# A change to a kernel

A Trainium2 kernel in raw Bass. Each change is traced through the code before it is run; then its result is given, and at the end why.

## The inputs

From the reference program:

~~~python
D_MODEL = 1024
BATCH = 1
SEQ = 256
DEPTH = 2
CHUNK = 64
Q_BLOCK = 128
N_A_LAYERS = DEPTH // 2
N_B_LAYERS = DEPTH - N_A_LAYERS
RWKV_HEAD = 64
RWKV_HEADS = D_MODEL // RWKV_HEAD
DECAY_LORA = 64
ICLR_LORA = 64
GATE_LORA = 160
LNX_EPS = 64e-5
MLA_HEADS = 16
QK_NOPE = 64
QK_ROPE = 32
V_HEAD = 64
Q_LORA = 384
KV_LORA = 256
ROPE_THETA = 10000.0
NEG_INF = -1e30
D_FF = 2816
CONV_W = 3
NORM_EPS = 1e-6
ROPE_THETA_2 = 500000.0
ROPE_FRACTION = 4
N_MIXERS = 2
DIFF_HEAD_DIM = 64
DIFF_HEADS = D_MODEL // (2 * DIFF_HEAD_DIM)
DIFF_V_DIM = 2 * DIFF_HEAD_DIM
DSA_HEAD_DIM = 64
DSA_HEADS = D_MODEL // DSA_HEAD_DIM
DSA_Q_RANK = D_MODEL // 4
IDX_HEADS = 8
IDX_DIM = 64
TOPK_MAX = 256
D_FF_2 = 4 * D_MODEL
N_DIFF_LAYERS = (DEPTH + 1) // 2
N_DSA_LAYERS = DEPTH // 2
_drawn_inputs = setup_inputs
def setup_inputs(seed=0):
    out = dict(first_inputs(seed))
    for name, value in second_inputs(seed + 1).items():
        if name != "x":
            out[name + "_2"] = value
    return out
def setup_inputs(seed=0):
    import zlib
    import numpy as np
    out = dict(_drawn_inputs(seed))
    spreads = {}
    factors = {'ffn_conv_b': 4.873,
     'a_w1': 6.473,
     'a_w2': 6.807,
     'norm_mix_2': 4.338,
     'norm_mlp_2': 3.507,
     'diff_q_norm_2': 8.0,
     'diff_k_norm_2': 8.0,
     'diff_lam_q1_2': 4.913,
     'diff_lam_k1_2': 8.0,
     'diff_subln_2': 5.899,
     'dsa_cq_norm_2': 7.153,
     'dsa_q_norm_2': 8.0,
     'dsa_k_norm_2': 8.0}
    for name, (base, spread) in spreads.items():
        noise = np.random.default_rng([zlib.crc32(name.encode()), seed]).standard_normal(out[name].shape)
        drawn = base * np.exp(spread * noise) if base else spread * noise
        out[name] = __import__('jax').numpy.asarray(drawn.astype(out[name].dtype))
    for name, factor in factors.items():
        out[name] = (out[name] * factor).astype(out[name].dtype)
    return out
~~~

## The kernel

This version passes the check below. Parts that the changes do not touch are left out, as marked.

~~~python
from contextlib import ExitStack
import math
import numpy as np
import concourse.bass as bass
from concourse import mybir
F32 = mybir.dt.float32
F32R = mybir.dt.float32r
I32 = mybir.dt.int32
ALU = mybir.AluOpType
ACT = mybir.ActivationFunctionType
AX_X = mybir.AxisListType.X
P = 128
T = 256
NT = T // P
D = 1024
KT = D // P
# ... lines 17 to 52 left out
def offsets(table):
    at, out = 0, {}
# ... lines 55 to 58 left out
def program(nc, d, out_d):
    COL, NCOL = offsets(COLS)
    ROW, NROW = offsets(ROWS)
    CON, NCON = offsets(CONSTS)
    ctx = ExitStack()
    with ctx:
        place = {}
        free = [nc.sbuf_base + -nc.sbuf_base % 32]
        def sb(name, shape, dt=F32):
            place[name] = free[0]
            free[0] += 4 * math.prod(shape[1:]) + (-4 * math.prod(shape[1:])) % 32
            return nc.alloc_sbuf_tensor_at(name, shape, dt, offset=place[name])
        def over(name, base, at, shape, dt=F32R):
            return nc.alloc_sbuf_tensor_at(name, shape, dt, offset=place[base] + 4 * at)
        def sem(name):
            return ctx.enter_context(nc.semaphore(name))
        ps = ctx.enter_context(nc.psum_tensor("ps", [P, 8, 512], F32))
        ringA = sb("ringA", [P, 2, 4096])
        ringB = sb("ringB", [P, 2, 4096])
        x = sb("x", [P, NT, D])
        NAR = 21632
        arena = sb("arena", [P, NAR])
        hT = sb("hT", [P, KT, T])
        xn = sb("xn", [P, NT, D])
        cols = sb("cols", [P, NCOL])
        rows = sb("rows", [P, NROW])
        con = sb("con", [P, NCON])
        masks = sb("masks", [P, len(MASKS), CH])
        posi = sb("posi", [P, NT], I32)
# ... lines 88 to 93 stand in the diff
        Bl = over("Bl", "arena", 12288, [P, 2, 2048])
        hTx = over("hTx", "arena", 16384, [P, 2, NAR - 16384])
        hTl, hTh = (hTx[:, i, 0:KT * T].rearrange("p (k t) -> p k t", k=KT) for i in range(2))
        hidh = over("hidh", "arena", 18432, [P, 2, 512])
        hidl = over("hidl", "arena", 19456, [P, 2, 512])
# ... lines 99 to 104 left out
        def row(name):
            a, n = ROW[name]
            return rows[:, a:a + n]
# ... lines 108 to 114 left out
        class Carve:
            def __init__(self, at=0):
                self.at = at
            def __call__(self, n):
                a = self.at
                self.at += n
                assert self.at <= NAR, self.at
# ... lines 122 to 127 left out
        rows_in = sem("rows_in")
        picks_in = sem("picks_in")
        x_in = sem("x_in")
# ... lines 131 to 136 stand in the diff
        bl_rdy = sem("bl_rdy")
        b_used = sem("b_used")
# ... lines 139 to 144 left out
        rms_rdy = sem("rms_rdy")
# ... lines 146 to 151 left out
        m_rdy = sem("m_rdy")
        mg_rdy = sem("mg_rdy")
        msd_rdy = sem("msd_rdy")
        x_done = sem("x_done")
# ... lines 156 to 158 left out
        h_rdy = sem("h_rdy")
        hs_rdy = sem("hs_rdy")
        gate_rdy = sem("gate_rdy")
        half_rdy = sem("half_rdy")
# ... lines 163 to 184 left out
        uq = {n: sem("uq_" + n) for n in ["hi", "lo", "cl"]}
        hd_go = sem("hd_go")
        hd_rdy = sem("hd_rdy")
        pre = {n: sem("at_" + n) for n in
               ["tsm", "src",
# ... lines 190 to 193 left out
                "gt", "hq",
                "pt", "pte", "dq", "sm", "sme",
                "o", "ov",
# ... lines 197 to 203 stand in the diff
               "kvu", "rope"]}
        def kview(name, w):
# ... lines 206 to 210 left out
        a_at = {}
# ... lines 212 to 246 left out
        NCH = {"ffn0": 11, "ffn1": 11, "mlp0": 8, "mlp1": 8}
# ... lines 248 to 262 left out
        def in_job(w, c):
            at, name = (4, "din2") if w == "din" else (2, "sin2")
# ... lines 265 to 275 left out
        MI = {n: i for i, n in enumerate(["o0", "ffn0", "o1", "ffn1", "o2", "mlp0", "o3", "mlp1"])}
        SD = {n: i for i, n in enumerate(
            ["lnxc0", "lnxc1", "lnxc2", "lnxc3", "ckv", "cq", "dq", "dk", "scq", "kidx", "sq", "sk"])}
        MG = {MI["ffn0"]: 0, MI["ffn1"]: 1}
        NI = {n: i for i, n in enumerate(["n0", "nf0", "n1", "nf1", "n2", "nm0", "n3", "nm1"])}
        def x_at(mi, t, half=1):
            return 4 * mi + 2 * t + half + 1
        INST = ["ffn0", "ffn1", "mlp0", "mlp1"]
# ... lines 284 to 298 left out
        SPLIT, a_free = {}, []
# ... lines 300 to 317 left out
        S0 = {w: 2 * SPLIT[a_at[w]] for w in INST}
# ... lines 319 to 323 left out
        def a_half(w, slot, half):
            if w.startswith("ffn"):
                return ringA[:, slot, :].rearrange("p (k j n) -> p k j n", k=KT, j=2)[
                    :, :, :, half * P:(half + 1) * P]
            return ringA[:, slot, :].rearrange("p (k n) -> p k n", k=KT)[
                :, :, half * T:(half + 1) * T]
        def a_split(w, buf, half):
            if w.startswith("ffn"):
                return buf[:, half, :].rearrange("p (k j n) -> p k j n", k=KT, j=2)
            return buf[:, half, :].rearrange("p (k n) -> p k n", k=KT)
# ... lines 334 to 353 left out
        R = [ringB[:, i // 2, 2048 * (i % 2):2048 * (i % 2) + 2048] for i in range(4)]
# ... lines 355 to 414 left out
        c.at = 6528
# ... lines 416 to 426 left out
        c.at = 20480
# ... lines 428 to 441 left out
        a_kvd, a_qd, a_qu = a_at["kvd"] % 2, a_at["qd"] % 2, [(a_at["qu"] + s) % 2 for s in range(2)]
        MW = [(kvdh, ringA[:, a_kvd, 0:2304], ringAl[:, a_kvd, 0:2304]),
              (qdh, ringA[:, a_qd, 0:3072], ringAl[:, a_qd, 0:3072]),
              (kvuh[0], kvuf[:, 0:2048], kvul[:, 0:2048]),
              (kvuh[1], kvuf[:, 2048:4096], kvul[:, 2048:4096]),
              (quh[0], ringA[:, a_qu[0], 0:2304], ringAl[:, a_qu[0], 0:2304]),
              (quh[1], ringA[:, a_qu[1], 0:2304], ringAl[:, a_qu[1], 0:2304])]
# ... lines 449 to 451 left out
        c.at = 18432
# ... lines 453 to 475 left out
        c.at = 16384
# ... lines 477 to 507 left out
        for c_ in range(NCK):
# ... lines 509 to 536 left out
        def _(sp):
# ... lines 538 to 551 left out
            def ffn_loads(w, gate_up):
# ... lines 553 to 575 left out
                def step(ch, par):
# ... lines 577 to 585 left out
                    if gate_up:
                        wo, kk_ = d["ffn_w_out%d" % n], 1
                    else:
                        wo, kk_ = d["mlp_w2_%d" % (n - 2)], 2
                    dst = ringB[:, bp, 0:2048 * kk_].rearrange("p (j k n) -> p j k n", j=2, k=kk_)
# ... lines 591 to 633 left out
            for t, half, o0, o1 in ((0, 1, 0, D), (1, 0, 0, 512), (1, 1, 512, D)):
                sp.wait_ge(x_done, x_at(7, t, half))
                sp.dma_start(od[:, t, o0:o1], x[:, t, o0:o1]).then_inc(out_done, 16)
            sp.wait_ge(out_done, 48)
        @block.tensor
        def _(pe):
            mm = nc.tensor.matmul
            def wait_a(i):
                pe.wait_ge(a_loaded[i % 2], 32 * (i // 2 + 1))
            def turn16(name):
                if name in ("o1", "o3"):
                    pe.wait_ge(pre["ov"], {"o1": 16, "o3": 40}[name])
                for t in range(NT):
                    if name in XN:
                        pe.wait_ge(xn_rdy, 2 * XN[name] + t + 1)
                    for k in range(KT):
                        o = (k % 2) * T + t * P
                        dst = ps[:, tbank(name, k // 2), o:o + P]
                        if name in LATE:
                            if k == 0:
                                pe.wait_ge(x_done, x_at(NI[name] - 1, t, 1 - t))
                            elif t and k == KT // 2:
                                pe.wait_ge(x_done, x_at(NI[name] - 1, t))
                            last = nc.tensor.transpose(dst, x[:, t, k * P:(k + 1) * P], ident)
                        elif name in NI:
                            last = mm(dst, x[:, t, k * P:(k + 1) * P], diag[:, t, :],
                                      start=True, stop=True)
                            if t == 0 and k == KT - 1:
# ... lines 662 to 668 stand in the diff
                            last.then_inc(tp_rdy, 1)
            def turn_tokens():
                rdy = 2 * XN["o0"]
                for c in range(NCK):
                    pe.wait_ge(*((wk["gx"], 1), (xn_rdy, rdy + 1), (wk["gx"], 2), (xn_rdy, rdy + 2))[c])
                    for p in range(KT):
                        o = (p % 2) * T + c * CH
                        for i in range(2):
                            r = head_rows(i)
                            last = mm(ps[r, tbank("o0", p // 2), o:o + CH],
# ... lines 679 to 685 left out
            def keep(n, b):
                for _ in range(n):
                    mm(ps[:, b, 0:T], ident, con[:, 0:T], start=True, stop=True)
# ... lines 689 to 709 left out
            def split_slot(a, banks, name=None, done=None, between=None, inside=None):
                n = A[a][0][2]
                for half in range(2):
                    ks = range(4 * half, 4 * half + 4)
                    pe.wait_ge(ah_rdy, 2 * SPLIT[a] + half + 1)
                    def product(t, left, right, start=False, stop=False, ready=None, ks=ks):
                        for k in ks:
                            if ready is not None and name and t == 0 and k % 2 == 0:
                                pe.wait_ge(ready, 4 * TI[name] + k // 2 + 1)
                            ins = mm(ps[:, banks[t], 0:n], left[:, k, t * P:(t + 1) * P],
                                     right[:, half, (k % 4) * n:(k % 4) * n + n],
                                     start=(start and k == 0), stop=(stop and k == KT - 1))
                        return ins
# ... lines 723 to 754 left out
            def out_proj(n):
                a = a_at["wo%d" % n]
                mi = MI["o%d" % n]
# ... lines 758 to 764 left out
            def ffn(w, nf):
                n = INST.index(w)
                g0 = G0[w]
# ... lines 768 to 784 left out
                def first(ch, half, single=False):
                    if not isinstance(ch, int) or g0 + ch >= 1:
                        pe.wait_ge(h_rdy, ch * 2 + (2 * g0 + half - 1))
                    for j in range(2):
                        o = ps[:, 4 + 2 * half + j, :]
                        if j == 0:
                            pe.wait_ge(ah_rdy, ch * 2 + (S0[w] + half + 1))
# ... lines 792 to 799 left out
                        if j == 0:
                            pe.wait_ge(al_rdy, ch * 2 + (S0[w] + half + 1))
                        for k in range(KT):
                            last = mm(o[:, T:2 * T], Al[:, half, k * T + j * P:k * T + j * P + P],
                                      hTh[:, k, :], start=False, stop=(k == KT - 1))
# ... lines 805 to 810 stand in the diff
                    if first_one and MI[w]:
                        pe.wait_ge(x_done, x_at(MI[w] - 1, 1))
                    parts = ((hidh, Bh), (hidh, Bl), (hidl, Bh))
                    order = [(f, i, c_) for f in range(nf) for i in range(3) for c_ in range(2)]
                    for t in range(NT):
                        if last_one and t and nf == 2:
                            order = [(f, i, c_) for c_ in range(2) for f in range(nf)
                                     for i in range(3)]
                        for n, (f, i, c_) in enumerate(order):
                            hb, wb = parts[i]
                            o = f * D + c_ * 512
                            last = mm(ps[:, 2 * t + c_, :],
                                      hb[:, half, f * T + t * P:f * T + t * P + P],
                                      wb[:, half, o:o + 512],
                                      start=(first_one and f == 0 and i == 0),
                                      stop=(last_one and f == nf - 1 and i == 2))
                            if last_one and t and nf == 2 and n == 5:
                                last.then_inc(half_rdy, 1)
                        if last_one:
                            last.then_inc(m_rdy, 1)
                    if not last_one:
                        last.then_inc(b_used, 1)
                n_in = {"ffn0": "nf0", "ffn1": "nf1", "mlp0": "nm0", "mlp1": "nm1"}[w]
                first_of_all()
                first(0, 1)
                second(0, 0, first_one=True)
                def step(ch, par):
                    if isinstance(ch, int) and ch == 0:
                        return
# ... lines 840 to 848 stand in the diff
                    wait_a(a)
                b = job_bank(j)
# ... lines 851 to 1020 left out
            for u, name in ORDER:
                c, l = divmod(u, 2)
                L = lanes[l]
                b = lane_bank(u, name)
                MT, NB, AK = L["MT"][c % 2], L["NB"][c % 2], L["AK"][c % 2]
# ... lines 1026 to 1135 left out
                last.then_inc(dn["turn"], 1)
            def down(i, b0, w, hi, lo, hi_rdy, lo_rdy):
# ... lines 1138 to 1144 stand in the diff
                    left, right, rdy = part
                    if rdy is None:
                        if i == 1:
                            small_turn(0, m_ckvn, 2, 1)
                        pe.wait_ge(dn["lo"], i + 1)
# ... lines 1150 to 1247 left out
                out(heads - 1)
            keep(6, 7)
# ... lines 1250 to 1256 stand in the diff
                   [kvul[:, 0:2048], kvul[:, 2048:4096]], (1, 4))
                if s == 0:
# ... lines 1259 to 1265 stand in the diff
                if s == 0:
                    pe.wait_ge(job_out, J["kvu"][0] + 8)
# ... lines 1268 to 1416 left out
        def _(act):
            chain = [0]
            A_ = nc.scalar.activation
            def link(ins):
                chain[0] += 1
                ins.then_inc(act_c, 1)
                act.wait_ge(act_c, chain[0])
            eps = con[:, CON["eps"][0]:CON["eps"][0] + 1]
            eps_l = con[:, CON["eps"][0] + 1:CON["eps"][0] + 2]
            def root(name, out, in_, n, e):
                act.wait_ge(ss_rdy, SD[name] + 1)
                if e is None:
                    ins = A_(out, in_, ACT.Sqrt, scale=1.0 / n)
                else:
                    ins = A_(out, in_, ACT.Sqrt, bias=e, scale=1.0 / n)
                ins.then_inc(sd_rdy, 1)
# ... lines 1433 to 1436 left out
            def norm(name):
                n = NI[name]
                for t in range(NT):
                    if n:
                        act.wait_ge(x_done, x_at(n - 1, t))
                    else:
                        act.wait_ge(x_in, 16 * (t + 1))
                    link(A_(xn[:, t, :], x[:, t, :], ACT.Square, accum_out=st[:, t:t + 1]))
                    A_(st[:, 2 + t:3 + t], st[:, t:t + 1], ACT.Sqrt, bias=eps, scale=1.0 / D
                       ).then_inc(rms_rdy, 1)
            def late_norm(name):
                for t in range(NT):
                    act.wait_ge(x_done, x_at(NI[name] - 1, t))
                    ins = A_(xn[:, t, :] if LATE[name] else junk, x[:, t, :], ACT.Square,
                             accum_out=st[:, t:t + 1])
                    if LATE[name] == 0:
                        ins.then_inc(rms_rdy, 1)
                        act.wait_ge(rms_rdy, 2 * NI[name] + t + 1)
                if LATE[name]:
                    link(ins)
                    A_(st[:, 2:4], st[:, 0:2], ACT.Sqrt, bias=eps, scale=1.0 / D).then_inc(rms_rdy, 2)
            def scaled(dst, p, t):
                return A_(dst, p, ACT.Copy, scale=st[:, 4 + t:5 + t])
            def turned(name, gain, gain2=None):
                n = TI[name]
                for k in range(4, 8):
                    act.wait_ge(tp_rdy, 4 * n + k // 2 + 1)
                    src = ps[:, tbank(name, k // 2), (k % 2) * T:(k % 2) * T + T]
                    if gain2:
                        A_(hT2[:, k, :], src, ACT.Copy, scale=col(gain2, k))
                    if gain:
                        A_(hT[:, k, :], src, ACT.Copy, scale=col(gain, k)).then_inc(ha_rdy, 1)
                    else:
# ... lines 1470 to 1486 stand in the diff
                    last = f(ps[:, bank(j) if b is None else b, :])
                last.then_inc(job_out, 1)
            def turned_split(name, gain=None):
                n = TI[name]
                for b in range(4):
                    act.wait_ge(tp_rdy, 4 * n + b + 1)
                    if gain is None:
# ... lines 1494 to 1499 left out
            def round_slot(a, half):
                act.wait_ge(a_loaded[a % 2], 32 * (a // 2 + 1))
                n = 2 * SPLIT[a] + half
                if n >= 2:
                    act.wait_ge(*a_free[n - 2])
                nc.scalar.copy(k_half(Ah[:, half, :], a, 0), k_half(ringA[:, a % 2, :], a, half)
                               ).then_inc(ah_rdy, 1)
            def round_a(w, ch, par, half):
                a0, g0 = a_at[w], G0[w]
                ap = (a0 + par) % 2
                act.wait_ge(a_loaded[ap], ch * 16 + (32 * ((a0 + par) // 2 + 1) - 16 * par))
                if not isinstance(ch, int) or ch >= 1:
                    act.wait_ge(f1_rdy, ch * 2 + (2 * g0 + half - 1))
                nc.scalar.copy(a_split(w, Ah, half), a_half(w, ap, half)).then_inc(ah_rdy, 1)
            def round_b(w, ch, par, half):
                g0 = G0[w]
                bp, n = (g0 + par) % 2, b_len(w)
                act.wait_ge(b_loaded[bp], ch * 16 + (32 * ((g0 + par) // 2 + 1) - 16 * par))
                if not isinstance(ch, int) or ch >= 1:
                    act.wait_ge(b_used, b_used_at(w, ch + -1, half))
                nc.scalar.copy(Bh[:, half, 0:n], ringB[:, bp, half * n:(half + 1) * n]
                               ).then_inc(bh_rdy, 1)
            def ffn_start(w, half):
                act.wait_ge(*a_free[S0[w] + half - 2])
                round_a(w, 0, 0, half)
            def ffn(w, gelu, then=None, norm_name=None):
                g0 = G0[w]
# ... lines 1527 to 1620 left out
            for s in range(4):
                act.wait_ge(wk["az"], s + 1)
                for q in range(2):
                    last = A_(fm(aT)[:, 2 * s + q, :], ps[:, s, q * T:(q + 1) * T], ACT.Sigmoid,
                              bias=col("a0", 2 * s + q))
# ... lines 1626 to 1681 left out
            def gn_square(c):
                act.wait_ge(wk["cen"], c + 1)
                A_(dl, chunk(ytok, c), ACT.Square).then_inc(wk["sqr"], 1)
            def gn_root(c):
                root("lnxc%d" % c, gs_[:, 32 + 8 * c:40 + 8 * c], gs_[:, 8 * c:8 * c + 8], HD, eps_l)
            for u, name in ORDER:
# ... lines 1688 to 1690 left out
                L = lanes[l]
                dst = {"MT": L["MT"][c % 2], "rhs": L["R"], "y0": L["u0"],
                       "Y": chunk(ytok, c)[:, l * 256:l * 256 + 256]}[name]
                act.wait_ge(wk["mm"], PE_N[u, name])
                nc.scalar.copy(dst, ps[:, lane_bank(u, name), 0:256]).then_inc(wk["cpa"], 1)
# ... lines 1696 to 1706 left out
            round_slot(a_at["wo0"], 0)
            turned_split("o0")
# ... lines 1709 to 1717 stand in the diff
            prime(ACT.Sqrt)
            def round_m(i, rdy, n):
                act.wait_ge(rdy, n)
# ... lines 1721 to 1728 stand in the diff
                per = 2 if diff else 1
                u0, h0 = 16 * layer, [0, 16, 24][layer]
# ... lines 1731 to 1734 left out
                def squares(h):
                    act.wait_ge(pre["ov"], h0 + h + 1)
                    for t in range(NT):
                        o = (8 * t + h) * P
                        ins = A_(d_sq[:, o:o + P], xn[:, t, h * P:(h + 1) * P], ACT.Square,
                                 accum_out=st[:, 24 + 8 * t + h:25 + 8 * t + h])
                    return ins
                for u in range(16):
# ... lines 1743 to 1748 left out
                    A_(pr[:, i, 0:P], s_[:, (u0 + u) % 3, 0:P], ACT.Exp, bias=nm[:, 0:1],
                       scale=-1.0, accum_out=sm[:, 0:1])
                    A_(pr[:, i, P:384], s_[:, (u0 + u) % 3, P:384], ACT.Exp, bias=nm[:, 1:2],
                       scale=-1.0, accum_out=sm[:, 1:2]).then_inc(pre["e"], 1)
# ... lines 1753 to 1790 left out
            def latent(n, b0, dst, gain, kts):
                act.wait_ge(dn["turn"], n)
                for k in range(kts):
                    last = A_(dst[:, k, :], ps[:, b0 + k // 2, (k % 2) * T:(k % 2) * T + T], ACT.Copy,
                              scale=col(gain, k))
# ... lines 1796 to 1831 left out
                               ps[0:QD, turn_at(s), :]).then_inc(dn["qto"], 1)
            attend(0, m_soft)
# ... lines 1834 to 1847 stand in the diff
            act.wait_ge(rs_rdy, LATE["n2"])
            def diff_turned(n, b, *copies):
# ... lines 1850 to 1853 left out
            for s in range(5):
# ... lines 1855 to 1860 left out
                elif s == 4:
                    act.wait_ge(pre["src2"], 1)
                    A_(d_lam[:, 2:4], d_lam[:, 0:2], ACT.Exp).then_inc(pre["osd"], 1)
# ... lines 1864 to 1874 left out
            A_(st[:, 40:56], st[:, 24:40], ACT.Sqrt, bias=eps, scale=0.5 / HD).then_inc(pre["osd"], 1)
# ... lines 1876 to 1900 left out
            aside(1, 3, *[lambda p, k=k: A_(s_cqTh[:, k, :], p[:, k * T:(k + 1) * T], ACT.Copy,
                                            scale=col("cq_n", k)) for k in range(2)])
# ... lines 1903 to 1945 left out
        def _(pool):
            chain = [0]
            G = nc.gpsimd
            def link(ins):
                chain[0] += 1
                ins.then_inc(pool_c, 1)
                pool.wait_ge(pool_c, chain[0])
            def head_gains():
# ... lines 1954 to 1957 left out
                for i, name in enumerate(("dqk", "sqk")):
                    link(G.tensor_tensor(col(name, 0), col(name, 0), col(name, 1), ALU.mult))
                a = CON["turned"][0]
                for name in ("dqk", "sqk"):
                    ins = G.tensor_scalar(col(name, 0), col(name, 0), con[:, a:a + 1],
                                          con[:, a + 1:a + 2], ALU.mult, ALU.add)
                ins.then_inc(pre["gt"], 1)
                pool.wait_ge(pre["gt"], 1)
            def empty_halves(qz, n):
# ... lines 1967 to 1972 stand in the diff
                pool.wait_ge(ah_rdy, n + 1)
                G.tensor_tensor(k_half(Al[:, half, :], a, 0), k_half(ringA[:, a % 2, :], a, half),
                                k_half(Ah[:, half, :], a, 0).bitcast(F32), ALU.subtract
                                ).then_inc(al_rdy, 1)
            for p0, p1 in ((32, 64), (64, P)):
                link(G.memset(sigg[p0:p1, T:2 * T], 0.0))
                last = G.memset(g2b_sb[p0:p1, :], 0.0)
# ... lines 1980 to 2008 left out
            def group_norm(c):
# ... lines 2010 to 2012 left out
                G.tensor_tensor(groups(y), groups(y), bc(g, 2, 64), ALU.subtract).then_inc(wk["cen"], 1)
# ... lines 2014 to 2017 left out
                G.tensor_tensor(y, y, chunk(vtok, c), ALU.add).then_inc(wk["yn"], 1)
# ... lines 2019 to 2038 left out
                group_norm(c)
            with_bonus(3, bv3).then_inc(wk["yn"], 1)
# ... lines 2041 to 2048 stand in the diff
            empty_halves(s_QZ, 2)
            pool.wait_ge(pre["ixs"], 9)
# ... lines 2051 to 2057 left out
        def _(dve):
            chain = [0]
            V = nc.vector
            def link(ins):
                chain[0] += 1
                ins.then_inc(dve_c, 1)
                dve.wait_ge(dve_c, chain[0])
            def late_scale(name):
                dve.wait_ge(rms_rdy, 2 * NI[name] + 2)
# ... lines 2067 to 2071 left out
            def norm(name, tiles=range(NT)):
                for t in () if name in LATE else tiles:
                    dve.wait_ge(rms_rdy, 2 * NI[name] + t + 1)
                    link(V.reciprocal(st[:, 4 + t:5 + t], st[:, 2 + t:3 + t]))
                    V.tensor_scalar(diag[:, t, :], ident, st[:, 4 + t:5 + t], None, ALU.mult
                                    ).then_inc(xn_rdy, 1)
            def turned(name, gain, gain2=None):
                n = TI[name]
                for k in range(4):
# ... lines 2081 to 2084 left out
                    if gain:
                        ins = V.tensor_scalar(hT[:, k, :], src, col(gain, k), None, ALU.mult)
                    else:
                        ins = V.tensor_copy(hT[:, k, :], src)
                    ins.then_inc(hv_rdy, 1)
# ... lines 2090 to 2118 stand in the diff
                    late_scale(name)
                for t in range(NT):
                    if t == 0 or not name:
                        dve.wait_ge(m_rdy, 2 * mi + t + 1)
                    for o0, o1 in ((0, D),) if t == 0 else ((0, 512), (512, D)):
                        if t and name:
# ... lines 2125 to 2131 stand in the diff
                                                         ALU.mult, ALU.add)
                        else:
                            ins = V.tensor_tensor(xt, xt, mt, ALU.add)
                        ins.then_inc(x_done, (o1 - o0) // 512)
                dve.wait_ge(x_done, x_at(mi, 1))
            def turned_split(name, gain=None):
# ... lines 2138 to 2151 left out
            def rest_slot(a, half):
                dve.wait_ge(ah_rdy, 2 * SPLIT[a] + half + 1)
                V.tensor_tensor(k_half(Al[:, half, :], a, 0), k_half(ringA[:, a % 2, :], a, half),
                                k_half(Ah[:, half, :], a, 0).bitcast(F32), ALU.subtract
                                ).then_inc(al_rdy, 1)
            def rest_a(w, ch, par, half):
                dve.wait_ge(ah_rdy, ch * 2 + (S0[w] + half + 1))
                V.tensor_tensor(a_split(w, Al, half), a_half(w, (a_at[w] + par) % 2, half),
                                a_split(w, Ah, half).bitcast(F32), ALU.subtract).then_inc(al_rdy, 1)
# ... lines 2161 to 2165 left out
            def ffn_start(w, half):
                rest_a(w, 0, 0, half)
            def ffn(w, layer=None, then=None):
                g0 = G0[w]
# ... lines 2170 to 2440 left out
            for u, name in ORDER:
# ... lines 2442 to 2444 left out
                L = lanes[l]
                p2 = ps[:, lane_bank(u, name), 0:256]
                dve.wait_ge(wk["mm"], PE_N[u, name])
                if name in ("nb", "sk"):
                    dst, m = (L["NB"], "incl") if name == "nb" else (L["AK"], "strict")
# ... lines 2450 to 2460 left out
                else:
                    dst = {"h1": "ua", "h2": "ub", "h3": "u1"}[name]
# ... lines 2463 to 2485 left out
            link(V.tensor_tensor(y3, y3, row("lnx_w")[:, 0:512], ALU.mult))
# ... lines 2487 to 2490 left out
            rest_slot(a_at["wo0"], 0)
            turned_split("o0")
# ... lines 2493 to 2506 stand in the diff
            rest_m(0)
            def attend(layer, dv, softs, scale, add):
# ... lines 2509 to 2511 left out
                def out(h):
                    dve.wait_ge(pre["o"], h0 + h + 1)
                    b = out_bank(h0, h, diff)
                    for t in range(NT):
                        dst = xn[:, t, h * dv:(h + 1) * dv]
# ... lines 2517 to 2633 left out
            for q in range(4):
                if q % 2 == 0:
                    heads_out(2 * q, m_KT, 4 * q)
                for t in range(NT):
                    dve.wait_ge(job_out, J["qu"][0] + 2 * q + t + 1)
                    c1, s1 = bc(cos1[:, t, :], 1, 4), bc(sin1[:, t, :], 1, 4)
                    hs = slice(4 * q, 4 * q + 4)
                    rotate(m_q[:, t, hs, 64:80], m_q[:, t, hs, 80:96], (c1, s1, s1, c1),
                           quarters(m_rt[:, 256 * t:256 * t + 256], 4, 16), done=dn["rope"])
            dve.wait_ge(job_out, J["qt1"][0] + 4)
            attend(0, 64, m_soft, 1.0 / math.sqrt(QD), cst("amask"))
            turned_split("o1")
# ... lines 2646 to 2655 stand in the diff
            def heads(src, t=None):
                if t is None:
# ... lines 2658 to 2849 left out
    parts = {"g0_mix": g["norm_g"][0, 0], "g0_ffn": g["norm_g"][0, 2], "g1_mix": g["norm_g"][1, 0],
             "g_kv": g["kv_norm_g"], "g1_ffn": g["norm_g"][1, 2], "n0_mix": g["norm_mix_2"][0],
             "n0_mlp": g["norm_mlp_2"][0], "n1_mix": g["norm_mix_2"][1], "n1_mlp": g["norm_mlp_2"][1],
             "mu": g["a_mu"][0], "w0": g["a_w0"], "a0": g["a_a0"], "k_k": g["a_k_k"],
             "k_a": g["a_k_a"], "r_k": g["a_r_k"], "kv_a": g["kv_a_norm_g"], "q_n": g["q_norm_g"],
             "cq_n": g["dsa_cq_norm_2"], "conv_w0": g["ffn_conv_w"][0], "conv_b0": g["ffn_conv_b"][0],
# ... lines 2856 to 2858 left out
        parts[n] = np.concatenate([np.tile(g[v].reshape(-1), 2) for v in names])
# ... lines 2860 to 2905 left out
~~~

## The check

Each version is built for the chip and then run in the instruction-level simulator with its race detector on. The run must end, and the outputs must be finite and agree with the reference within bounds. A version can fail by a data race, a semaphore race, a deadlock, NaN or inf, wrong values, a read of memory that it has not written, or a refusal by the build. The simulator fills memory that was never written with NaN and refuses most reads of bytes that still belong to an earlier tile.

## Change 1, to the kernel above

~~~diff
--- before.py
+++ after.py
@@ -88,6 +88,7 @@
         cs2 = sb("cs2", [P, 2, NT, 8])
         st = sb("st", [P, 256])
         gt = sb("gt", [P, 4 * 64])
+        hs = sb("hs", [P, 16])
         Ah = over("Ah", "arena", 0, [P, 2, 2048])
         Al = over("Al", "arena", 4096, [P, 2, 2048])
         Bh = over("Bh", "arena", 8192, [P, 2, 2048])
@@ -131,6 +132,7 @@
         a_loaded = [sem("a_loaded0"), sem("a_loaded1")]
         b_loaded = [sem("b_loaded0"), sem("b_loaded1")]
         a_used = sem("a_used")
+        wm_rdy, sq_rdy = sem("wm_rdy"), sem("sq_rdy")
         ah_rdy = sem("ah_rdy")
         al_rdy = sem("al_rdy")
         bh_rdy = sem("bh_rdy")
@@ -197,7 +199,7 @@
                 "dt", "dte", "sq7",
                 "ix", "ixr", "ixs"]}
         dn = {n: sem("dn_" + n) for n in
-              ["hi", "lo",
+              ["hi", "hq", "lo",
                "h2", "l2",
                "pe", "out",
                "turn", "th", "tl", "kt", "kto", "qto",
@@ -662,7 +664,7 @@
                                 if name == "n0":
                                     warm(6)
                                 else:
-                                    keep(2, 0)
+                                    keep(1, 0)
                         else:
                             last = nc.tensor.transpose(dst, xn[:, t, k * P:(k + 1) * P], ident)
                         if t == 1 and k % 2:
@@ -805,6 +807,27 @@
                         if single and j == 0 and nf == 1:
                             last.then_inc(gate_rdy, 1)
                     last.then_inc(f1_rdy, 1)
+                def second_pair(ch):
+                    parts = ((hidh, Bh), (hidh, Bl), (hidl, Bh))
+                    def product(half, t, c_):
+                        for i in range(3):
+                            hb, wb = parts[i]
+                            ins = mm(ps[:, 2 * t + c_, :], hb[:, half, t * P:t * P + P],
+                                     wb[:, half, c_ * 512:c_ * 512 + 512],
+                                     start=False, stop=(half == 1 and i == 2))
+                        return ins
+                    pe.wait_ge(bl_rdy, ch * 2 + (2 * g0 + 1))
+                    pe.wait_ge(h_rdy, ch * 2 + (2 * g0 + 1))
+                    product(0, 0, 0)
+                    product(0, 0, 1)
+                    product(0, 1, 0)
+                    pe.wait_ge(bl_rdy, ch * 2 + (2 * g0 + 2))
+                    pe.wait_ge(h_rdy, ch * 2 + (2 * g0 + 2))
+                    product(1, 0, 0)
+                    product(1, 0, 1).then_inc(m_rdy, 1)
+                    product(1, 1, 0).then_inc(half_rdy, 1)
+                    product(0, 1, 1).then_inc(b_used, 1)
+                    product(1, 1, 1).then_inc(m_rdy, 1)
                 def second(ch, half, first_one=False, last_one=False):
                     pe.wait_ge(bl_rdy, ch * 2 + (2 * g0 + half + 1))
                     pe.wait_ge(h_rdy, ch * 2 + (2 * g0 + half + 1))
@@ -840,9 +863,13 @@
                     first(ch, 0)
                     second(ch + -1, 1)
                     first(ch, 1, single=isinstance(ch, int) and ch == NCH[w] - 1)
-                    second(ch, 0)
+                    if nf == 1 and isinstance(ch, int) and ch == NCH[w] - 1:
+                        second_pair(ch)
+                    else:
+                        second(ch, 0)
                 chunk_walk(pe, w, step)
-                second(NCH[w] - 1, 1, last_one=True)
+                if nf == 2:
+                    second(NCH[w] - 1, 1, last_one=True)
             def feature_job(a0, j0, s, xi):
                 a, j = a0 + s // 2, j0 + s
                 if s % 2 == 0:
@@ -1138,7 +1165,7 @@
                 n0 = 0 if i == 0 else 4 * TI["n1"]
                 wh = MW[i][0].rearrange("p (k n) -> p k n", k=KT)
                 wl = MW[i][2].rearrange("p (k n) -> p k n", k=KT)
-                pe.wait_ge(dn["hi"], i + 1)
+                pe.wait_ge(*((dn["hi"], 1), (dn["hq"], 1))[i])
                 rest, low = (hi, wl, None), (lo, wh, lo_rdy)
                 parts = ((hi, wh, hi_rdy), rest, low) if i == 0 else ((hi, wh, hi_rdy), low, rest)
                 for part in parts:
@@ -1250,7 +1277,7 @@
             turn16("n1")
             down(0, 0, KV_LORA + QK_ROPE, h2h, h2l, dn["h2"], dn["l2"])
             down(1, 2, Q_LORA, hTh, hTl, ha_rdy, hv_rdy)
-            pe.wait_ge(dn["hi"], 4)
+            pe.wait_ge(dn["hi"], 3)
             pe.wait_ge(dn["th"], 1)
             for s in range(2):
                 up(J["kvu"][0] + 4 * s, 512, [1024 * s, 1024 * s + 512], ckvTh, ckvTl, kvuh,
@@ -1259,7 +1286,7 @@
                     small_turn(2, m_cqn, 3, 2)
             pe.wait_ge(dn["th"], 2)
             for s in range(2):
-                pe.wait_ge(dn["hi"], 5 + s)
+                pe.wait_ge(dn["hi"], 4 + s)
                 wh, wl = [[w[:, k * 768:(k + 1) * 768] for k in range(3)]
                           for w in (MW[4 + s][0], MW[4 + s][2])]
                 up(J["qu"][0] + 4 * s, 384, [0, 384], cqTh, cqTl, wh, wl, (2, 5 + s))
@@ -1470,17 +1497,50 @@
                         nc.scalar.copy(hT[:, k, :], src).then_inc(ha_rdy, 1)
             def head_root(name, i):
                 root(name, st[:, 192 + 32 * i:224 + 32 * i], st[:, 128 + 32 * i:160 + 32 * i], HD, eps)
-            def res_root(mi):
+            def square(dst, src, at, ready=None):
+                ins = A_(dst, src, ACT.Square, accum_out=hs[:, at:at + 1])
+                if ready is None:
+                    link(ins)
+                else:
+                    ins.then_inc(sq_rdy, 1)
+                    act.wait_ge(sq_rdy, ready)
+            def part_mean(dst, at):
+                link(A_(hs[:, dst:dst + 1], hs[:, at:at + 1], ACT.Identity, bias=eps, scale=1.0 / D))
+            def whole_root(dst, at, part):
+                return A_(st[:, dst:dst + 1], hs[:, at:at + 1], ACT.Sqrt, bias=hs[:, part:part + 1],
+                          scale=1.0 / D)
+            def res_late_root(mi):
+                for t, first, out in ((0, 1, 4), (1, 3, 0)):
+                    act.wait_ge(m_rdy, 2 * mi + t + 1)
+                    square(ps[:, out, :], ps[:, first, :], 4 * t, ready=2 * mi + t + 1)
+                    part_mean(4 * t + 1, 4 * t)
+                    act.wait_ge(wm_rdy, 2 * mi + t + 1)
+                    square(ps[:, first - 1, :], ps[:, first - 1, :], 4 * t + 2)
+                    whole_root(10 + t, 4 * t + 2, 4 * t + 1).then_inc(msd_rdy, 1)
+            def first_halves(mi):
                 for t in range(NT):
-                    m = ps[:, 2 * t:2 * t + 2, :].rearrange("p b n -> p (b n)")
-                    if mi in MG:
-                        act.wait_ge(mg_rdy, 2 * MG[mi] + t + 1)
-                        link(A_(m, m, ACT.Square, accum_out=st[:, 8 + t:9 + t]))
+                    act.wait_ge(wm_rdy, 2 * mi + t + 1)
+                    square(ps[:, 2 * t, :], ps[:, 2 * t, :], 4 * t)
+                    part_mean(4 * t + 1, 4 * t)
+            def res_norm(mi):
+                def own(t):
+                    act.wait_ge(m_rdy, 2 * mi + t + 1)
+                    square(ps[:, 2 * t, :], ps[:, 2 * t + 1, :], 4 * t + 2, ready=2 * mi + t + 1)
+                    whole_root(10 + t, 4 * t + 2, 4 * t + 1).then_inc(msd_rdy, 1)
+                def summed(t, half):
+                    o = slice(512 * half, 512 * half + 512)
+                    act.wait_ge(x_done, x_at(mi, t, half))
+                    square(xn[:, t, o], x[:, t, o], 8 + 4 * t + 2 * half)
+                    if half:
+                        whole_root(2 + t, 10 + 4 * t, 9 + 4 * t).then_inc(rms_rdy, 1)
                     else:
-                        act.wait_ge(m_rdy, 2 * mi + t + 1)
-                        link(A_(xn[:, t, :], m, ACT.Square, accum_out=st[:, 8 + t:9 + t]))
-                    A_(st[:, 10 + t:11 + t], st[:, 8 + t:9 + t], ACT.Sqrt, bias=eps, scale=1.0 / D
-                       ).then_inc(msd_rdy, 1)
+                        part_mean(9 + 4 * t, 8 + 4 * t)
+                own(0)
+                summed(0, 0)
+                own(1)
+                summed(0, 1)
+                summed(1, 0)
+                summed(1, 1)
             def job(j, *copies, b=None):
                 act.wait_ge(job_rdy, j + 1)
                 for f in copies:
@@ -1709,9 +1769,9 @@
             round_slot(a_at["wo0"], 1)
             for half in range(2):
                 round_slot(a_at["wo0"] + 1, half)
+            first_halves(0)
             ffn_start("ffn0", 0)
-            res_root(0)
-            norm("nf0")
+            res_norm(0)
             turned_split("nf0", "g0_ffn")
             ffn_start("ffn0", 1)
             ffn("ffn0", True)
@@ -1721,8 +1781,7 @@
                 nc.scalar.copy(MW[i][0], MW[i][1]).then_inc(dn["hi"], 1)
             act.wait_ge(f1_rdy, 2 * (G0["ffn0"] + NCH["ffn0"]))
             round_m(0, a_loaded[a_kvd], 32 * (a_at["kvd"] // 2 + 1))
-            res_root(1)
-            round_m(1, a_loaded[a_qd], 32 * (a_at["qd"] // 2 + 1))
+            res_late_root(1)
             def attend(layer, softs):
                 s_, pr, pT = soft(softs)
                 diff = layer == 1
@@ -1834,14 +1893,14 @@
             turned_split("o1")
             for half in range(2):
                 round_slot(a_at["wo1"] + 1, half)
+            first_halves(2)
             ffn_start("ffn1", 0)
-            res_root(2)
-            norm("nf1")
+            res_norm(2)
             turned_split("nf1", "g1_ffn")
             ffn_start("ffn1", 1)
             ffn("ffn1", True, "din")
             prime(ACT.Sqrt)
-            res_root(3)
+            res_late_root(3)
             turned_split("n2", "n0_mix")
             round_slot(a_at["din"], 1)
             late_norm("n2")
@@ -1967,6 +2026,11 @@
                 link(G.memset(pairs(qz)[64:128, :, 0, :], 0.0))
                 G.memset(pairs(qz)[0:64, :, 1, :], 0.0).then_inc(qz_rdy, 1)
                 pool.wait_ge(qz_rdy, n)
+            def rest_first(w):
+                pool.wait_ge(al_rdy, S0[w])
+                pool.wait_ge(ah_rdy, S0[w] + 1)
+                G.tensor_tensor(a_split(w, Al, 0), a_half(w, a_at[w] % 2, 0),
+                                a_split(w, Ah, 0).bitcast(F32), ALU.subtract).then_inc(al_rdy, 1)
             def rest_slot(a, half):
                 n = 2 * SPLIT[a] + half
                 pool.wait_ge(al_rdy, n)
@@ -2041,8 +2105,13 @@
             pool.wait_ge(wk["cs"], 1)
             pool.wait_ge(cols_in, 16)
             head_gains()
+            rest_first("ffn0")
+            pool.wait_ge(a_loaded[a_qd], 32 * (a_at["qd"] // 2 + 1))
+            pool.wait_ge(dn["hi"], 1)
+            G.tensor_copy(MW[1][0], MW[1][1]).then_inc(dn["hq"], 1)
             for half in range(2):
                 rest_slot(a_at["wo1"], half)
+            rest_first("ffn1")
             pool.wait_ge(x_done, x_at(MI["ffn1"], 1))
             empty_halves(d_QZ, 1)
             pool.wait_ge(x_done, x_at(MI["mlp0"], 1))
@@ -2090,29 +2159,56 @@
             def mview(t):
                 return ps[:, 2 * t:2 * t + 2, :].rearrange("p b n -> p (b n)")
             def res_norm(mi, gain, following):
-                dve.wait_ge(rows_in, 16)
-                for t in range(NT):
+                lo, hi = slice(0, 512), slice(512, D)
+                def weighted(t, o):
+                    return V.tensor_tensor(xn[:, t, o], mview(t)[:, o], row(gain)[:, o], ALU.mult)
+                def root(t):
                     dve.wait_ge(msd_rdy, 2 * mi + t + 1)
                     link(V.reciprocal(st[:, 12 + t:13 + t], st[:, 10 + t:11 + t]))
-                    link(V.scalar_tensor_tensor(xn[:, t, :], mview(t), st[:, 12 + t:13 + t], row(gain),
-                                                ALU.mult, ALU.mult))
-                    if t == 1:
-                        norm(following, [0])
-                    V.tensor_tensor(x[:, t, :], x[:, t, :], xn[:, t, :], ALU.add).then_inc(x_done, 2)
+                def summed(t, o):
+                    V.scalar_tensor_tensor(x[:, t, o], xn[:, t, o], st[:, 12 + t:13 + t], x[:, t, o],
+                                           ALU.mult, ALU.add).then_inc(x_done, 1)
+                dve.wait_ge(rows_in, 16)
+                dve.wait_ge(*a_free[2 * SPLIT[a_at["wo%d" % (mi // 2)]] + 1])
+                for t in range(NT):
+                    weighted(t, lo).then_inc(wm_rdy, 1)
+                dve.wait_ge(sq_rdy, 2 * mi + 1)
+                link(weighted(0, hi))
+                root(0)
+                summed(0, lo)
+                summed(0, hi)
+                dve.wait_ge(sq_rdy, 2 * mi + 2)
+                link(weighted(1, hi))
+                root(1)
+                summed(1, lo)
+                norm(following, [0])
+                summed(1, hi)
                 dve.wait_ge(x_done, x_at(mi, 1))
             def res_late(mi, gain):
-                dve.wait_ge(rows_in, 16)
-                for t in range(NT):
-                    dve.wait_ge(m_rdy, 2 * mi + t + 1)
-                    V.tensor_tensor(xn[:, t, :], mview(t), row(gain), ALU.mult).then_inc(mg_rdy, 1)
-                dve.wait_ge(mg_rdy, 2 * MG[mi] + 2)
-                for t in range(NT):
+                lo, hi = slice(0, 512), slice(512, D)
+                def weighted(t, o):
+                    return V.tensor_tensor(xn[:, t, o], mview(t)[:, o], row(gain)[:, o], ALU.mult)
+                def root(t):
                     dve.wait_ge(msd_rdy, 2 * mi + t + 1)
                     link(V.reciprocal(st[:, 12 + t:13 + t], st[:, 10 + t:11 + t]))
-                    for o0, o1 in ((0, D),) if t == 0 else ((0, 512), (512, D)):
-                        V.scalar_tensor_tensor(x[:, t, o0:o1], xn[:, t, o0:o1], st[:, 12 + t:13 + t],
-                                               x[:, t, o0:o1], ALU.mult, ALU.add
-                                               ).then_inc(x_done, (o1 - o0) // 512)
+                def summed(t, o):
+                    V.scalar_tensor_tensor(x[:, t, o], xn[:, t, o], st[:, 12 + t:13 + t], x[:, t, o],
+                                           ALU.mult, ALU.add).then_inc(x_done, 1)
+                dve.wait_ge(rows_in, 16)
+                dve.wait_ge(m_rdy, 2 * mi + 1)
+                weighted(0, lo).then_inc(wm_rdy, 1)
+                dve.wait_ge(sq_rdy, 2 * mi + 1)
+                weighted(0, hi)
+                dve.wait_ge(half_rdy, mi // 2 + 1)
+                weighted(1, lo).then_inc(wm_rdy, 1)
+                root(0)
+                summed(0, lo)
+                dve.wait_ge(sq_rdy, 2 * mi + 2)
+                link(weighted(1, hi))
+                summed(0, hi)
+                root(1)
+                summed(1, lo)
+                summed(1, hi)
                 dve.wait_ge(x_done, x_at(mi, 1))
             def res_plain(mi, name=None):
                 if name:
@@ -2125,7 +2221,7 @@
                             if o0:
                                 dve.wait_ge(m_rdy, 2 * mi + 2)
                             else:
-                                dve.wait_ge(half_rdy, {"nm0": 1, "nm1": 2}[name])
+                                dve.wait_ge(half_rdy, {"nm0": 3, "nm1": 4}[name])
                         xt, mt = x[:, t, o0:o1], mview(t)[:, o0:o1]
                         if name:
                             ins = V.scalar_tensor_tensor(xt, mt, st[:, 4 + t:5 + t], xt,
@@ -2493,14 +2589,14 @@
             rest_slot(a_at["wo0"], 1)
             for half in range(2):
                 rest_slot(a_at["wo0"] + 1, half)
-            ffn_start("ffn0", 0)
             res_norm(0, "g0_res", "nf0")
             norm("nf0", [1])
             turned_split("nf0", "g0_ffn")
+            dve.wait_ge(al_rdy, S0["ffn0"] + 1)
             ffn_start("ffn0", 1)
             ffn("ffn0", 0)
             def rest_m(i):
-                dve.wait_ge(dn["hi"], i + 1)
+                dve.wait_ge(*((dn["hi"], 1), (dn["hq"], 1), *((dn["hi"], j) for j in (2, 3, 4, 5)))[i])
                 V.tensor_tensor(MW[i][2], MW[i][1], MW[i][0].bitcast(F32), ALU.subtract
                                 ).then_inc(dn["lo"], 1)
             res_late(1, "g0_fres")
@@ -2646,10 +2742,10 @@
             dve.wait_ge(al_rdy, 2 * SPLIT[a_at["wo1"]] + 2)
             for half in range(2):
                 rest_slot(a_at["wo1"] + 1, half)
-            ffn_start("ffn1", 0)
             res_norm(2, "g1_res", "nf1")
             norm("nf1", [1])
             turned_split("nf1", "g1_ffn")
+            dve.wait_ge(al_rdy, S0["ffn1"] + 1)
             ffn_start("ffn1", 1)
             ffn("ffn1", 1, "din")
             res_late(3, "g1_fres")
~~~

### Trace

1. The hunks in order:
- `hs` [P,16] in SBUF.
- Semaphores `wm_rdy`, `sq_rdy`, `dn["hq"]`.
- `keep(2, 0)` becomes `keep(1, 0)`, bank 0.
- PE `second_pair` replaces the last `second(ch, 0)` and `second(.., 1, last_one=True)` for nf == 1: banks 0 to 3, `m_rdy`, `half_rdy`, `b_used`.
- PE waits on `dn["hi"]` renumbered.
- ACT: `res_root` splits into `first_halves`, `res_norm` and `res_late_root` (banks 0 to 4, `hs`, `st`). `round_m(1)` is removed.
- Pool: `rest_first` (Al half 0, `al_rdy`) and a copy into `MW[1][0]`.
- DVE: `res_norm` and `res_late` rewritten by halves, `half_rdy` constants 3 and 4, `rest_m` waits renumbered, `ffn_start(.., 0)` replaced by a wait on `al_rdy`.

2. `second_pair`, ch = 10. Bank 0 gets product(0,0,0) and (1,0,0). Bank 1 gets (0,0,1) and (1,0,1). Bank 2 gets (0,1,0) and (1,1,0). Bank 3 gets (0,1,1) and (1,1,1). All four banks receive both halves with three parts each. `start=False` is right, because chunk 0 opened the banks with `first_one`. `m_rdy` rises at (1,0,1), when banks 0 and 1 are whole. `half_rdy` rises at (1,1,0), bank 2 whole. The second `m_rdy` is at (1,1,1), bank 3 whole. The Trainium skill states that matmuls complete in program order, so these signals are sound.

3. `b_used`: the old code raised it once for (10, 0) and not for the last half. The new code raises it once, on product(0,1,1), the final reader of Bh, Bl and hid half 0. The count is unchanged. Could waiting for half 1 before this increment deadlock? `round_b(10, half 1)` waits for `b_used_at(w, 9, 1)`, which `second(9, 1)` gave earlier in the same step. The printed producers need nothing from (10, 0).

4. `half_rdy` now counts ffn0 1, ffn1 2, mlp0 3, mlp1 4. `mi // 2 + 1` gives 1 for mi = 1 and 2 for mi = 3, and `res_plain` uses 3 and 4. These agree.

5. `wm_rdy` and `sq_rdy` each get two increments per mi in 0, 1, 2, 3, so 2mi+1 and 2mi+2 fit. Only DVE raises the first and only ACT the second. `msd_rdy` still gets two per mi. `rms_rdy` for nf0 (NI = 1) gets 3 and 4 from `summed(t, 1)`, replacing `norm("nf0")`. For nf1 it is the same.

6. `res_late` banks, mi = 1. ACT waits `m_rdy` 3, squares bank 1 into bank 4, and raises `sq_rdy` 3. DVE reads bank 0 meanwhile, and reads bank 1 only after `sq_rdy` 3. ACT touches bank 0 only after `wm_rdy` 3. Is bank 4 free? Its readers made the hidden half 0, and PE waited for `h_rdy` of both halves before the products that precede `m_rdy`. For t = 1, ACT squares bank 3 into bank 0. DVE's bank 0 read ended at `wm_rdy` 3 and ACT's in-place square was linked. DVE reads bank 3 after `sq_rdy` 4. Bank 2 is read by DVE after `half_rdy`, then squared by ACT after `wm_rdy` 4. No bank has two engines at once.

7. Next PE writer. `keep(6, 7)` uses bank 7. `turn16("n2")`, if late, starts at `x_done` 14, given by `summed(0, hi)`. DVE passed `sq_rdy` 8 and linked its bank 3 read before that, so only ACT's bank 2 square may remain. In the old order ACT could still be squaring banks 2 and 3 when 14 was reached, so the turn's banks had to avoid them; `tbank` itself is left out. Bank 4 was finished at `sq_rdy` 7.

8. `res_norm`, mi = 0. DVE waits for `a_free[2*SPLIT[wo0]+1]`, then reads banks 0 and 2 while PE fills 1 and 3. Are banks 0 and 2 whole? `a_free` must let ACT overwrite Ah, and DVE overwrite Al behind it. It therefore follows every product of half 1, which are the last of the n = 512 columns of slot 0. The body that defines it is left out, but its use fixes that meaning. These products need the last turned k-tiles, and matmuls complete in program order, so `xn` as the projection's source is done too.

9. `own(0)` waits `m_rdy` 1 and squares bank 1 into bank 0; DVE's `weighted(0, lo)` was seen through `wm_rdy` 1 in `first_halves`. DVE reads bank 1 after `sq_rdy` 1. `own(1)` repeats this on banks 3 and 2. `keep(1, 0)` in the nf0 turn needs `xn_rdy`, which DVE raises after `summed(1, lo)`, beyond both `own` calls. Bank 0 is quiet then.

10. Circular wait? ACT runs own(0), summed(0,0), own(1), summed(0,1), summed(1,0), summed(1,1). DVE gives x_done 1 and 2 after msd 1, then waits sq 2, gives 3, then `norm(following, [0])` waits for rms 3. ACT reaches that after x_done 2. DVE then gives 4. It advances.

11. Sums: `part_mean` gives one half's sum/D + eps, and the root adds the other half's sum/D with that as bias, so eps enters once. `hs` indices reach 14 of 16. `own` reads `hs` 4t+1, written by `first_halves` and linked.

12. DVE reads of its own results: `weighted(t, lo)` raises `wm_rdy` without a DVE wait. The skill warns that DRAIN does not make such a read safe. In both routines `root(t)` waits `msd_rdy`, which ACT gives after waiting the matching `wm_rdy`. `weighted(0, hi)` in `res_late` is unlinked, but `summed(0, hi)` follows linked later instructions on a strict FIFO engine. ACT overwrites `xn` halves only after the corresponding `x_done`.

13. Pool `rest_first`: it waits `al_rdy` S0 and `ah_rdy` S0+1 and writes Al half 0. DVE waits `al_rdy` S0+1 before half 1. Increments from the two engines are thus ordered, for ffn1 too, where DVE first waits for Pool's two `rest_slot` increments.

14. Renumbering: `dn["hi"]` now counts i = 0, 2, 3, 4, 5 as 1 to 5. PE waits 3 for kvu and 4+s for qu. `rest_m` picks hi 1, hq 1, hi 2 to 5. `down(1)` waits `hq` 1. `dn["lo"]` keeps its numbers, and `rest_m(1)` waits `hq`, so lo 2 still implies that Pool has read ringA.

15. Where is `qdh`? Pool writes it after hi 1, which ACT gives once `f1_rdy` shows all first products done, while `second_pair` may still read Bh, Bl and hid (arena 8192 to 16384 and 18432 to 20480). The old copy followed `res_root(1)`. Its carve is left out. kvdh and qdh take 5376 words, which fits in the 8192 words of Ah and Al, and kvdh already had to be safe at that moment. The printed lines show no overlap.

16. Legality: Pool's copy has SBUF operands only, and ACT's PSUM writes are 4-byte. `hs` adds 64 bytes. DVE reuses the name `hs` locally for a slice, but its new helpers never use the tile. Whether hidden ACT lines rebind it cannot be seen.

17. Weighing: no fault is established. The riskiest access is Pool's early write of `MW[1][0]`, held by `pool.wait_ge(dn["hi"], 1)` behind ACT's `f1_rdy` wait. If it fails, a data race there is most likely. The forecast is a pass.

Verdict before the run: it passes the check (chance of passing: 77 in 100).

### Result

The version passed the check. It also gave the right result on a Trainium2 chip.

## Why change 1 passed

A near version failed with a semaphore race:

~~~text
SemaphoreRace: Activation (I-8155) increments semaphore 221:dn_hi from 2 to 3 and is not ordered after PE (I-3321)'s wait for it >= 2, which can be met by Pool (I-9583) (incremented it to 2) and also by this update: on hardware the wait may pass after either.
~~~

From that version to this one:

~~~diff
--- before.py
+++ after.py
@@ -200,5 +200,5 @@
                 "ix", "ixr", "ixs"]}
         dn = {n: sem("dn_" + n) for n in
-              ["hi", "lo",
+              ["hi", "hq", "lo",
                "h2", "l2",
                "pe", "out",
@@ -1166,5 +1166,5 @@
                 wh = MW[i][0].rearrange("p (k n) -> p k n", k=KT)
                 wl = MW[i][2].rearrange("p (k n) -> p k n", k=KT)
-                pe.wait_ge(dn["hi"], i + 1)
+                pe.wait_ge(*((dn["hi"], 1), (dn["hq"], 1))[i])
                 rest, low = (hi, wl, None), (lo, wh, lo_rdy)
                 parts = ((hi, wh, hi_rdy), rest, low) if i == 0 else ((hi, wh, hi_rdy), low, rest)
@@ -1278,5 +1278,5 @@
             down(0, 0, KV_LORA + QK_ROPE, h2h, h2l, dn["h2"], dn["l2"])
             down(1, 2, Q_LORA, hTh, hTl, ha_rdy, hv_rdy)
-            pe.wait_ge(dn["hi"], 4)
+            pe.wait_ge(dn["hi"], 3)
             pe.wait_ge(dn["th"], 1)
             for s in range(2):
@@ -1287,5 +1287,5 @@
             pe.wait_ge(dn["th"], 2)
             for s in range(2):
-                pe.wait_ge(dn["hi"], 5 + s)
+                pe.wait_ge(dn["hi"], 4 + s)
                 wh, wl = [[w[:, k * 768:(k + 1) * 768] for k in range(3)]
                           for w in (MW[4 + s][0], MW[4 + s][2])]
@@ -2109,5 +2109,5 @@
             pool.wait_ge(a_loaded[a_qd], 32 * (a_at["qd"] // 2 + 1))
             pool.wait_ge(dn["hi"], 1)
-            G.tensor_copy(MW[1][0], MW[1][1]).then_inc(dn["hi"], 1)
+            G.tensor_copy(MW[1][0], MW[1][1]).then_inc(dn["hq"], 1)
             for half in range(2):
                 rest_slot(a_at["wo1"], half)
@@ -2597,5 +2597,5 @@
             ffn("ffn0", 0)
             def rest_m(i):
-                dve.wait_ge(dn["hi"], i + 1)
+                dve.wait_ge(*((dn["hi"], 1), (dn["hq"], 1), *((dn["hi"], j) for j in (2, 3, 4, 5)))[i])
                 V.tensor_tensor(MW[i][2], MW[i][1], MW[i][0].bitcast(F32), ALU.subtract
                                 ).then_inc(dn["lo"], 1)
~~~

The place most likely to break was the count behind `MW[1][0]`, whose rounding moved from ACT to Pool. PE in `down(1, ...)` and DVE in `rest_m(1)` must start only after that copy. Now Pool's `G.tensor_copy(MW[1][0], MW[1][1]).then_inc(dn["hq"], 1)` is the only printed increment of `hq`, and both readers wait `(dn["hq"], 1)`. The rounds of i = 0, 2, 3, 4, 5 raise `hi` to 1 to 5 from ACT, matching the waits 1, 3, and `4 + s`.

In the near version Pool raised `dn["hi"]` too. The message names Pool (I-9583) raising it to 2, ACT (I-8155) raising it from 2 to 3, and PE's wait >= 2 (I-3321). ACT's increment is likely the round of i = 2, and PE's wait likely `pe.wait_ge(dn["hi"], i + 1)` at i = 1. Nothing orders ACT's increment behind that wait or behind Pool's increment, so ACT's could supply the 2 while Pool's copy is unfinished, and PE would read incomplete `qdh`. That is harmful on a chip too, though no chip run of the near version is shown.

The rule, from the message, is that an increment able to meet a wait meant for another must be ordered after that wait or after the increments that the wait counts. Before the change ACT produced all six rounds on one queue, so 2 meant i = 1 was done.

The trace in hindsight. The forecast was right. Step 14 decided it: its values recount correctly (`hi` 1 to 5, `hq` 1, PE waits 3 and `4 + s`). It checked the numbers but never said that two producers on one count would be the danger, so the main risk is closed by its facts rather than by its argument. Step 17 ranked the overwrite of `MW[1][0]` instead.

Step 7 rested on the unseen `tbank`, step 8 on the unseen definition of `a_free`, step 15 on the unseen carve of `qdh` and an inference from `kvdh`, and step 16 left the ACT lines that might rebind `hs` open. The pass, on simulator and chip, shows no fault from these in the runs made; it does not print those lines.

To carry over. When one of a series of jobs moves to another engine, list every engine that raises the shared semaphore and check whether another engine's increment can meet the moved job's wait; if so, a count of its own, as `hq` here, separates them.
